# A change to a kernel

A Trainium2 kernel in raw Bass. Each change is traced through the code before it is run; then its result is given, and at the end why.

## The inputs

From the reference program:

~~~python
D_MODEL = 1024
BATCH = 1
SEQ = 512
DEPTH = 1
CHUNK = 64
MIX_WIDTH = D_MODEL
GM_WIDTH = MIX_WIDTH // 2
GM_BLOCK = 128
GM_GROUPS = 4
GM_CH = GM_WIDTH // GM_GROUPS
MLA_HEADS = 8
QK_NOPE = 64
QK_ROPE = 32
QK_DIM = QK_NOPE + QK_ROPE
V_DIM = 64
MLA_WIDTH = MLA_HEADS * V_DIM
Q_LORA = 384
KV_LORA = 256
ROPE_THETA = 10000.0
Q_BLOCK = 128
IN_COLS = 2 * GM_WIDTH + Q_LORA + KV_LORA + QK_ROPE
N_EXPERTS = 64
TOP_K = 8
N_GROUPS = 8
TOPK_GROUPS = 4
EXPERT_FF = 256
SHARED_FF = 256
ROUTED_SCALE = 2.5
EXPERT_BLOCK = 8
EPS = 1e-6
kernel_name = "hybrid_gmlp_mla_moe_adaln_trunk"
_drawn_inputs = setup_inputs
def setup_inputs(seed: int = 0) -> dict:
    key = jax.random.key(seed)
    ks = jax.random.split(key, 32)
    L, D = DEPTH, D_MODEL
    def nrm(k, shape, scale):
        return jax.random.normal(k, shape, dtype=jnp.float32) * scale
    def gain(k, shape):
        return 1.0 + 0.02 * jax.random.normal(k, shape, dtype=jnp.float32)
    offset = jax.random.randint(ks[2], (BATCH, 1), 0, 256, dtype=jnp.int32) * CHUNK
    positions = offset + jnp.arange(SEQ, dtype=jnp.int32)[None, :]
    return {
        "x": nrm(ks[0], (BATCH, SEQ, D), 1.0),
        "c": nrm(ks[1], (BATCH, D), 1.0),
        "positions": positions,
        "norm_mix_g": gain(ks[3], (L, D)),
        "norm_ffn_g": gain(ks[4], (L, D)),
        "w_ada": nrm(ks[5], (L, D, 6 * D), 0.5 * D ** -0.5),
        "b_ada": nrm(ks[6], (L, 6 * D), 0.02),
        "w_in": nrm(ks[7], (L, D, IN_COLS), D ** -0.5),
        "gm_ln_g": gain(ks[8], (L, GM_GROUPS, GM_CH)),
        "gm_ln_b": nrm(ks[9], (L, GM_GROUPS, GM_CH), 0.02),
        "gm_ws": nrm(ks[10], (L, GM_GROUPS, GM_BLOCK, GM_BLOCK), GM_BLOCK ** -0.5),
        "gm_bs": gain(ks[11], (L, GM_GROUPS, GM_BLOCK)),
        "q_a_g": gain(ks[12], (L, Q_LORA)),
        "w_q_up": nrm(ks[13], (L, Q_LORA, MLA_HEADS * QK_DIM), Q_LORA ** -0.5),
        "kv_a_g": gain(ks[14], (L, KV_LORA)),
        "w_kv_up": nrm(ks[15], (L, KV_LORA, MLA_HEADS * (QK_NOPE + V_DIM)), KV_LORA ** -0.5),
        "q_norm_g": gain(ks[16], (L, QK_DIM)),
        "k_norm_g": gain(ks[17], (L, QK_DIM)),
        "out_norm_g": gain(ks[18], (L, MIX_WIDTH)),
        "w_out": nrm(ks[19], (L, MIX_WIDTH, D), MIX_WIDTH ** -0.5),
        "w_router": nrm(ks[20], (L, D, N_EXPERTS), D ** -0.5),
        "router_bias": nrm(ks[21], (L, N_EXPERTS), 0.01),
        "w_exp_gate": nrm(ks[22], (L, N_EXPERTS, D, EXPERT_FF), D ** -0.5),
        "w_exp_up": nrm(ks[23], (L, N_EXPERTS, D, EXPERT_FF), D ** -0.5),
        "w_exp_down": nrm(ks[24], (L, N_EXPERTS, EXPERT_FF, D), EXPERT_FF ** -0.5),
        "w_sh_gate": nrm(ks[25], (L, D, SHARED_FF), D ** -0.5),
        "w_sh_up": nrm(ks[26], (L, D, SHARED_FF), D ** -0.5),
        "w_sh_down": nrm(ks[27], (L, SHARED_FF, D), SHARED_FF ** -0.5),
    }
def setup_inputs(seed=0):
    import zlib
    import numpy as np
    out = dict(_drawn_inputs(seed))
    spreads = {}
    factors = {'norm_mix_g': 4.232,
     'gm_ln_g': 27.906,
     'gm_ln_b': 32.392,
     'gm_bs': 23.117,
     'q_a_g': 8.0,
     'kv_a_g': 4.703,
     'q_norm_g': 5.923,
     'k_norm_g': 8.0,
     'out_norm_g': 3.948,
     'norm_ffn_g': 2.926}
    for name, (base, spread) in spreads.items():
        noise = np.random.default_rng([zlib.crc32(name.encode()), seed]).standard_normal(out[name].shape)
        drawn = base * np.exp(spread * noise) if base else spread * noise
        out[name] = __import__('jax').numpy.asarray(drawn.astype(out[name].dtype))
    for name, factor in factors.items():
        out[name] = (out[name] * factor).astype(out[name].dtype)
    return out
~~~

## The kernel

This version passes the check below. Parts that the changes do not touch are left out, as marked.

~~~python
from contextlib import ExitStack
import numpy as np
import concourse.bass as bass
from concourse import mybir
F32 = mybir.dt.float32
F32R = mybir.dt.float32r
I32 = mybir.dt.int32
ALU = mybir.AluOpType
ACT = mybir.ActivationFunctionType
AX = mybir.AxisListType
P = 128
KB = 1024
# ... lines 13 to 25 left out
def trunk_kernel(nc, a, out):
    S, D = a["x"].shape[1:]
    T = S // P
    C = D // P
    GW = a["gm_ln_g"].shape[1] * a["gm_ln_g"].shape[2]
    GG, GB = a["gm_ws"].shape[1:3]
    QL, KL = a["q_a_g"].shape[1], a["kv_a_g"].shape[1]
    QC, KC = QL // P, KL // P
    QD = a["q_norm_g"].shape[1]
    H = a["w_q_up"].shape[2] // QD
    KVD = a["w_kv_up"].shape[2] // H
# ... lines 37 to 39 left out
    RH = ROPE // 2
    IN = a["w_in"].shape[2]
    LAT = IN - 2 * GW
    NE, _, FF = a["w_exp_gate"].shape[1:]
    FC = FF // P
# ... lines 45 to 53 stand in the diff
    inv_freq = (1.0 / (np.float32(ROPE_THETA) ** (np.arange(0, ROPE, 2, dtype=np.float32) / np.float32(ROPE)))).astype(np.float32)
    h2_dram = nc.dram_tensor("h2_rows", [S, D + NE], F32).ap()
    out_rows = out.rearrange("b s d -> (b s) d")
    with ExitStack() as ctx:
# ... lines 58 to 60 left out
        def at(name, kb, shape, dt=F32):
            return nc.alloc_sbuf_tensor_at(name, shape, dt, offset=base + int(kb * KB))
        def sem(name):
            return ctx.enter_context(nc.semaphore(name))
# ... lines 65 to 80 stand in the diff
        w_q = at("w_q_sb", 126, [P, QC, H * QD])
        w_kv = at("w_kv_sb", 135, [P, KC, H * KVD])
        q = at("q_sb", 96, [P, T, H, QD])
        k = at("k_sb", 108, [P, T, H, QD])
# ... lines 85 to 111 left out
        gffn = at("gffn", 124, [P, D])
# ... lines 113 to 135 left out
        HC = C // 2
# ... lines 137 to 163 left out
        place = [186.0]
        def small(name, shape, dt=F32):
            t = at(name, place[0], shape, dt)
            place[0] += -(-int(np.prod(shape[1:])) // 8) / 32
            assert place[0] <= 207, name
            return t
        ident = small("ident", [P, P])
        ones = small("ones", [P, P])
# ... lines 172 to 175 left out
        part = small("part", [P, 1])
        backward = small("backward", [P, T])
        epsc = small("epsc", [P, 1])
# ... lines 179 to 186 stand in the diff
        latss = small("latss", [P, T, 2])
        qkss = small("qkss", [P, 2, T, H])
        oss = small("oss", [P, T, 2])
        xeT_high.append(at("xeT_high1", place[0], [P, C, P], F32R))
        xeT_low.append(at("xeT_low1", place[0] + 4, [P, C, P], F32R))
# ... lines 192 to 198 stand in the diff
        kva_g = small("kva_g", [P, KC])
        qn_g = small("qn_g", [P, QD])
        kn_g = small("kn_g", [P, QD])
# ... lines 202 to 205 left out
        ang = small("ang", [P, T, RH])
        turns = small("turns", [P, T, RH])
        cos = small("cos", [P, T, RH])
        sin = small("sin", [P, T, RH])
# ... lines 210 to 212 left out
        slots = [small(f"slots{i}", [P, 2]) for i in range(4)]
        list_i = small("list_i", [P, 2 * MAXX], I32)
        list_f = small("list_f", [P, 2 * MAXX])
# ... lines 216 to 229 stand in the diff
            "up_mm", "up_ok", "sq_ok", "ssq_ok", "qstd_ok", "ang_ok", "trig_ok", "qk_ok", "qkT_tr", "qkT_ok"))
        (s_mm, nmax_ok, exp_ok, pT_tr, pT_ok, av_mm, o_ok, mix_v, oss_ok, ostd_ok, orstd_ok, mix_ok, mixT_tr, out_mm,
         x1_ok, ss2_ok, std2_ok, h2_ok, st_h2, h2T_tr, h2T_ok, rt_mm, sco_ok, selm_ok, pos_mm, lmat_ok, list_mm,
         list_ok) = (sem(n) for n in (
# ... lines 234 to 236 left out
        flip_set, key_ok, key_tr, found_ok, found_tr, foundT_ok, flip_mm, src_ok, wts_ok, st_w, w_ok = (sem(n) for n in (
            "flip_set", "key_ok", "key_tr", "found_ok", "found_tr", "foundT_ok", "flip_mm", "src_ok", "wts_ok", "st_w", "w_ok"))
        (sgu_mm, ssilu_ok, shw_ok, shT_tr, shT_ok, sd_mm, sh_ok) = (sem(n) for n in (
            "sgu_mm", "ssilu_ok", "shw_ok", "shT_tr", "shT_ok", "sd_mm", "sh_ok"))
        ld_gu = [[sem(f"ld_gu{half}_{i}") for i in range(2)] for half in range(2)]
        ld_d = [sem("ld_d0"), sem("ld_d1")]
        ld_xe = [sem(f"ld_xe{i}") for i in range(4)]
        gu_high_ok = [sem("gu_high0_ok"), sem("gu_high1_ok")]
        gu_low_ok = [sem("gu_low0_ok"), sem("gu_low1_ok")]
        (d_high_ok, d_low_ok, xe_high_ok, xe_low_ok, hwT_high_ok, hwT_low_ok, gu_mm0, st_y, bias_zero, wup_high_ok, wup_ok, latT_low_ok, wout_high_ok, wout_ok, mixT_high_ok, mixT_low_ok) = (sem(n) for n in (
            "d_high_ok", "d_low_ok", "xe_high_ok", "xe_low_ok", "hwT_high_ok", "hwT_low_ok", "gu_mm0", "st_y", "bias_zero", "wup_high_ok", "wup_ok", "latT_low_ok", "wout_high_ok", "wout_ok", "mixT_high_ok", "mixT_low_ok"))
        (oh_ok, idx_mm, idx_ok, xeT_tr, gu_mm, silu_ok, hw_ok, hwT_tr, d_mm,
         oute_ok, st_x, posx_ok) = (sem(n) for n in (
# ... lines 250 to 269 left out
        apart_sem = {"sp": sem("sp_apart"), "pool": sem("pool_apart")}
# ... lines 271 to 281 left out
        def extra_blocks(eng, step):
            eng.wait_ge(list_ok, 2)
            n = eng.value_load(nextra[0:1, 0:1], min_val=0, max_val=MAXX)
            with eng.If(n > 0):
                with eng.Fori(0, n) as i:
# ... lines 287 to 293 stand in the diff
        w_ada_v = a["w_ada"][0].rearrange("(p c) n -> p c n", c=C)
        def bcast(ap, n):
            return ap.rearrange("l n -> (l n)").unsqueeze(0).to_broadcast([P, n])
        lat_cuts = [(n0, min(n0 + BANK, LAT)) for n0 in range(0, LAT, BANK)]
# ... lines 298 to 303 left out
        ups = [(w_q_high[:], w_q_low[:], w_q[:])] + [(w_kv_high[c][:], w_kv_low[:, c], w_kv[:, c]) for c in range(KC)]
        block = ctx.enter_context(nc.Block())
        @block.sync
# ... lines 307 to 337 stand in the diff
            sp.wait_ge(proj_mm, U0 + T)
            sp.dma_start(w_out[:, 0:C // 2], w_out_v[:, 0:C // 2]).then_inc(ld_wout[0], 16)
            sp.dma_start(w_r[:], a["w_router"][0].rearrange("(p c) n -> p c n", c=C)).then_inc(ld["wr"], 16)
            sp.wait_ge(qk_ok, 2)
            sp.dma_start(gffn[:], bcast(a["norm_ffn_g"], D)).then_inc(ld["gffn"], 16)
            for t in range(T - 1):
                sp.wait_ge(h2_ok, t + 1)
                sp.dma_start(h2_dram[t * P:(t + 1) * P, 0:D], h2[:, t]).then_inc(st_h2, 16)
            sp.wait_ge(out_mm, 2 * T)
            for dst, name in ((ws_g, "w_sh_gate"), (ws_u, "w_sh_up")):
                sp.dma_start(dst[:], a[name][0].rearrange("(p c) n -> p c n", c=C)).then_inc(ld["wsh"], 16)
            sp.wait_ge(h2_ok, T)
            sp.dma_start(h2_dram[(T - 1) * P:T * P, 0:D], h2[:, T - 1]).then_inc(st_h2, 16)
            sp.dma_start(ws_d[:], a["w_sh_down"][0].rearrange("(p c) n -> p c n", c=FC)).then_inc(ld["wsd"], 16)
            def load_gate_up(e, i, half):
                for m, w in enumerate(("w_exp_gate", "w_exp_up")):
                    src = a[w][0, bass.ds(e, 1)].rearrange("o (p c) n -> p (o c) n", c=C)[:, half * HC:(half + 1) * HC, :]
                    sp.dma_start(w_gu[half][i][:, m], src).then_inc(ld_gu[half][i], 16)
            def load_down(e, i):
                src = a["w_exp_down"][0, bass.ds(e, 1)].rearrange("o (p c) n -> p (o c) n", c=FC)
                for j in range(FC):
                    sp.dma_start(w_d[i][:, j], src[:, j]).then_inc(ld_d[i], 16)
# ... lines 360 to 384 left out
        def _(pool):
            pool.memset(ones[:], 1.0).then_inc(consts, 1)
            pool.memset(epsc[:], EPS).then_inc(consts, 1)
            pool.wait_ge(consts, 2)
            pool.affine_select(out=ident[:], in_=ones[:], compare_op=ALU.is_equal, fill=0.0, base=0, pattern=[[-1, P]], channel_multiplier=1).then_inc(consts, 1)
            pool.iota(tok[:], pattern=[[P, T]], base=0, channel_multiplier=1, allow_small_or_imprecise_dtypes=True).then_inc(consts, 1)
            for i in range(RH):
                last = pool.memset(freq[:, i:i + 1], float(inv_freq[i]))
            last.then_inc(consts, 1)
            pool.affine_select(out=tri[:], in_=ones[:], compare_op=ALU.is_gt, fill=0.0, base=0, pattern=[[1, P]], channel_multiplier=-1).then_inc(consts, 1)
            pool.affine_select(out=gtri[:], in_=ones[:, 0:N_GROUPS ** 2].rearrange("p (a b) -> p a b", a=N_GROUPS), compare_op=ALU.is_gt, fill=0.0, base=0,
                               pattern=[[1, N_GROUPS], [-1, N_GROUPS]], channel_multiplier=0).then_inc(consts, 1)
# ... lines 397 to 411 stand in the diff
                if n % 2 == 0:
                    pool.wait_ge(ld_wout[i // 2], 16)
                if n == 2:
# ... lines 415 to 420 left out
            pool.affine_select(out=flip[:], in_=ones[:], compare_op=ALU.is_equal, fill=0.0, base=1 - P, pattern=[[1, P]], channel_multiplier=1).then_inc(flip_set, 1)
            pool.iota(eblk[:, 0], pattern=[[0, 3], [1, NE]], base=0, channel_multiplier=0, allow_small_or_imprecise_dtypes=True)
            pool.iota(eblk[:, 1], pattern=[[P, 3], [0, NE]], base=P, channel_multiplier=0, allow_small_or_imprecise_dtypes=True).then_inc(pool_step, 1)
# ... lines 424 to 429 left out
            def scatter(rows, i):
                apart(pool, "pool")
                pool.indirect_dma_start(out_rows, bass.IndirectOffsetOnAxis(ap=rows, axis=0), oute[i][:], None,
                                        bounds_check=last_row, oob_is_err=False, compute_op=ALU.add).then_inc(st_y, 16)
            pool.wait_ge(wts_ok, 1)
            pool.dma_start(h2_dram.rearrange("(t p) d -> p t d", p=P)[:, :, D:D + NE], wts[:]).then_inc(st_w, 16)
# ... lines 436 to 464 left out
        @block.tensor
        def _(pe):
            def three_passes(dst, xh, xl, wh, wl, start, stop):
# ... lines 468 to 531 stand in the diff
                ada_sum(ADA_FIRST + T + t)
            pe.wait_ge(latn_ok, 1)
            pe.wait_ge(proj_ok, V0 + T)
            for c in range(QC + KC):
                for t in range(T):
                    src = lat[:, t, c:QL:QC] if c < QC else lat[:, t, QL + c - QC:QL + KL:KC]
                    last = pe.transpose(bank[2 + c][:, t * P:(t + 1) * P], src, ident[:])
# ... lines 539 to 552 stand in the diff
                        last = three_passes(bank[i % 8][:, 0:n1 - n0], latT_high[:, c0 + c, tokens], latT_low[c0 + c][:, tokens], wh, wl, c == 0, c == cn - 1)
                    last.then_inc(up_mm, 1)
            pe.wait_ge(ld["wu"], 16)
# ... lines 556 to 568 left out
            pe.wait_ge(proj_ok, U0 + T)
            head_transposes(0, q)
            pe.wait_ge(v_ok, 1)
            for g in range(GG):
                pe.matmul(bank[(7, 0, 1, 6)[g]][:], ws_raw[:, g, :], v[:, :, g * P:(g + 1) * P], start=True, stop=True).then_inc(gate_mm, 1)
            head_transposes(1, k)
            pe.wait_ge(qkT_ok, 4 * T)
            pe.wait_ge(gate_ok, GG)
            def scores(i):
# ... lines 578 to 580 left out
                pe.matmul(bank[i % NSB][:, 0:(t + 1) * P], qT[0:QD, hd, t * P:(t + 1) * P], kT[0:QD, hd, 0:(t + 1) * P], start=True, stop=True).then_inc(s_mm, 1)
# ... lines 582 to 707 left out
            pe.wait_ge(ld["wsh"], 32)
# ... lines 709 to 723 left out
            pe.wait_ge(ld["wsd"], 16)
# ... lines 725 to 729 left out
            pe.transpose(bank[1][:, 0:P], found[:], ident[:]).then_inc(found_tr, 1)
# ... lines 731 to 745 left out
            pe.matmul(bank[6][:, 0:2 * MAXX], ones[0:MAXX, :], lmat[0:MAXX], start=True, stop=True).then_inc(list_mm, 1)
# ... lines 747 to 760 left out
                gate_up(0, n, n)
                hidden_T(0, n)
                down(n)
# ... lines 764 to 772 stand in the diff
                (ln_b[:], bcast(a["gm_ln_b"].rearrange("l g c -> l (g c)"), GW)),
                (bsT[:], a["gm_bs"].rearrange("l g t -> t (l g)")),
                (qa_g[:], a["q_a_g"].rearrange("l (p c) -> p (l c)", c=QC)),
                (kva_g[:], a["kv_a_g"].rearrange("l (p c) -> p (l c)", c=KC)),
                (qn_g[:], bcast(a["q_norm_g"], QD)),
                (kn_g[:], bcast(a["k_norm_g"], QD)),
                (on_g[:], a["out_norm_g"].rearrange("l (p c) -> p (l c)", c=C)),
                (rbias[:], bcast(a["router_bias"], NE)),
            ]
# ... lines 782 to 814 stand in the diff
            act.wait_ge(lrstd_ok, 1)
            for t in range(T):
                for s, (n0, n1) in enumerate(((0, QL), (QL, QL + KL))):
                    last = act.activation(lat[:, t, n0:n1], lat[:, t, n0:n1], ACT.Copy, scale=latss[:, t, s:s + 1])
            last.then_inc(latn_ok, 1)
            act.wait_ge(ld["wq"], 32)
            act.wait_ge(proj_mm, V0)
            for high, _, whole in ups:
                act.copy(high, whole).then_inc(wup_high_ok, 1)
            def gelu(dst, i, t):
                act.wait_ge(proj_mm, i + 1)
                act.activation(dst[:, t, :], bank[2 + i % 4][:, 0:GW], ACT.Gelu).then_inc(proj_ok, 1)
            for t in range(T):
                gelu(v, V0 + t, t)
                copy_mod(ADA_FIRST + T + t)
            for c in range(QC + KC):
                act.wait_ge(latT_tr, c + 1)
# ... lines 832 to 838 stand in the diff
            act.wait_ge(kpe_ok, T)
            HH = H // 2
            for t in range(T):
                for m in range(4):
                    i = 4 * t + m
                    act.wait_ge(up_mm, i + 1)
                    if m < 2:
                        act.copy(q[:, t, m * HH:(m + 1) * HH, :], bank[i % 8][:, 0:HH * QD].rearrange("p (h d) -> p h d", h=HH)).then_inc(up_ok, 1)
                    else:
                        src = bank[i % 8][:].rearrange("p (h d) -> p h d", h=HH)
                        act.copy(k[:, t, (m - 2) * HH:(m - 1) * HH, 0:NOPE], src[:, :, 0:NOPE])
                        act.copy(vv[:, t, (m - 2) * HH:(m - 1) * HH, :], src[:, :, NOPE:KVD]).then_inc(up_ok, 1)
                for s, z in enumerate((q, k)):
# ... lines 852 to 854 left out
                    act.activation(sq[:, s], z[:, t], ACT.Square).then_inc(sq_ok, 1)
            act.wait_ge(ssq_ok, 2 * T)
            act.activation(qkss[:], qkss[:], ACT.Sqrt, bias=epsc[:], scale=1.0 / QD).then_inc(qstd_ok, 1)
            act.wait_ge(g1_ok, 1)
            for t in range(T):
                gelu(u, U0 + t, t)
            for i in range(4 * T):
# ... lines 862 to 864 left out
                if s and r == 0:
                    act.wait_ge(gate_ok, GG)
                act.copy((qT, kT)[s][0:QD, half * 4:half * 4 + 4, t * P:(t + 1) * P], bank[2 + i % 4][0:QD, :].rearrange("p (h n) -> p h n", h=4)).then_inc(qkT_ok, 1)
            def exponential(i):
# ... lines 869 to 872 left out
                act.activation(prob[i % NPB][:, 0:(t + 1) * P], bank[i % NSB][:, 0:(t + 1) * P], ACT.Exp, bias=nmax[:, t, hd:hd + 1],
                               accum_out=den[:, t, hd:hd + 1]).then_inc(exp_ok, 1)
            def prob_copy(i):
# ... lines 876 to 879 left out
                act.copy(probT[i % NPB][:, 0:(t + 1) * P], bank[NSB + i % NTB][:, 0:(t + 1) * P]).then_inc(pT_ok, 1)
# ... lines 881 to 886 left out
            act.activation(oss[:], oss[:], ACT.Sqrt, bias=epsc[:], scale=1.0 / GW).then_inc(ostd_ok, 1)
# ... lines 888 to 891 left out
            for c in range(C):
                act.wait_ge(mixT_tr, c + 1)
                act.activation(mixT_high[:, c, :], bank[c % 6][:], ACT.Copy, scale=on_g[:, c:c + 1]).then_inc(mixT_high_ok, 1)
# ... lines 895 to 999 left out
        def _(dve):
            steps = [0]
            def link(ins):
# ... lines 1003 to 1010 stand in the diff
            link(dve.tensor_tensor(ang[:], posf[:].unsqueeze(2).to_broadcast([P, T, RH]), freq[:].unsqueeze(1).to_broadcast([P, T, RH]), ALU.mult))
            link(dve.tensor_scalar(turns[:], ang[:], float(1.0 / (2 * np.pi)), MAGIC, ALU.mult, ALU.add))
            link(dve.tensor_scalar(turns[:], turns[:], -MAGIC, None, ALU.add))
            for piece in TWO_PI:
                link(dve.scalar_tensor_tensor(ang[:], turns[:], -piece, ang[:], ALU.mult, ALU.add))
# ... lines 1016 to 1069 stand in the diff
            for c in range(QC + KC):
                dve.wait_ge(latT_ok, c + 1)
                gain = qa_g[:, c:c + 1] if c < QC else kva_g[:, c - QC:c - QC + 1]
                dve.scalar_tensor_tensor(latT_low[c][:], bank[2 + c][:], gain, latT_high[:, c, :].bitcast(F32), ALU.mult, ALU.subtract).then_inc(latT_low_ok, 1)
            for t in range(T):
                dve.wait_ge(proj_ok, V0 + t + 1)
# ... lines 1076 to 1083 left out
            dve.wait_ge(ld["small"], 16 * NSMALL)
# ... lines 1085 to 1090 left out
            dve.tensor_tensor(v[:], v[:], ln_b[:].unsqueeze(1).to_broadcast([P, T, GW]), ALU.add).then_inc(v_ok, 1)
            link(dve.tensor_scalar(qn_g[:], qn_g[:], scale, None, ALU.mult))
            for i in range(2 * T):
                t, s = divmod(i, 2)
                dve.wait_ge(sq_ok, i + 1)
                dve.tensor_reduce(qkss[:, s, t, :], sq[:, s], AX.X, ALU.add).then_inc(ssq_ok, 1)
            dve.wait_ge(qstd_ok, 1)
            link(dve.reciprocal(qkss[:], qkss[:]))
            dve.wait_ge(trig_ok, 2)
            dve.wait_ge(ssq_ok, 2 * T)
            for s, (z, gain) in enumerate(((q, qn_g), (k, kn_g))):
# ... lines 1102 to 1115 left out
                dve.tensor_tensor(z2, rt[2][:], rt[3][:], ALU.add).then_inc(qk_ok, 1)
                dve.wait_ge(qk_ok, s + 1)
            dve.wait_ge(proj_ok, U0 + T)
            for g in range(GG):
                dve.wait_ge(gate_mm, g + 1)
                dve.scalar_tensor_tensor(mixed[:, :, g * P:(g + 1) * P], bank[(7, 0, 1, 6)[g]][:].rearrange("p (t n) -> p t n", t=T), bsT[:, g:g + 1],
                                         u[:, :, g * P:(g + 1) * P], ALU.add, ALU.mult).then_inc(gate_ok, 1)
# ... lines 1123 to 1127 left out
            def outputs(t):
                dve.wait_ge(av_mm, (t + 1) * H)
                link(dve.reciprocal(den[:, t, :], den[:, t, :]))
                dve.tensor_tensor(mixed[:, t, GW:D].rearrange("p (h d) -> p h d", h=H), bank[6 + t % 2][:].rearrange("p (h d) -> p h d", h=H),
                                  den[:, t, :].unsqueeze(2).to_broadcast([P, H, VD]), ALU.mult).then_inc(o_ok, 1)
# ... lines 1133 to 1139 left out
            dve.wait_ge(gate_ok, GG)
# ... lines 1141 to 1146 left out
            dve.reciprocal(oss[:], oss[:]).then_inc(orstd_ok, 1)
            dve.wait_ge(orstd_ok, 1)
            for t in range(T):
                last = dve.tensor_scalar(mixed[:, t, 0:GW], mixed[:, t, 0:GW], oss[:, t, 0:1], None, ALU.mult)
            last.then_inc(mix_v, 1)
            for c in range(C):
# ... lines 1153 to 1159 stand in the diff
                for m in range(2):
                    i = 2 * t + m
                    cols = slice(m * BANK, (m + 1) * BANK)
                    dve.wait_ge(out_mm, i + 1)
                    dve.tensor_tensor(xtmp[:, cols], bank[i % 4][:], mod[:, GATE1, cols], ALU.mult).then_inc(x1_ok, 1)
                    dve.wait_ge(x1_ok, i + 1)
                    link(dve.tensor_tensor(x[:, t, cols], x[:, t, cols], xtmp[:, cols], ALU.add))
                dve.tensor_tensor_reduce(h2[:, t], x[:, t], x[:, t], 1.0, 0.0, ALU.mult, ALU.add, ss[:, t:t + 1]).then_inc(ss2_ok, 1)
            def norm2(t):
# ... lines 1169 to 1171 left out
                dve.tensor_tensor(h2[:, t], h2[:, t], mod[:, SH2], ALU.add).then_inc(h2_ok, 1)
# ... lines 1173 to 1205 left out
            dve.tensor_tensor(keys[:].rearrange("p s h e -> p h s e"), selm[:].rearrange("p (h s) e -> p h s e", h=2),
                              backward[:].rearrange("p (h s) -> p h s", h=2).unsqueeze(3).to_broadcast([P, 2, 2, NE]), ALU.mult).then_inc(key_ok, 1)
# ... lines 1208 to 1210 left out
            dve.scalar_tensor_tensor(wts[:], comb[:], ROUTED_SCALE, wsum[:].unsqueeze(2).to_broadcast([P, T, NE]), ALU.mult, ALU.mult).then_inc(wts_ok, 1)
# ... lines 1212 to 1271 left out
            for r in range(P // 8):
                best = found[:, 8 * r:8 * r + 8]
                now = bank[0][:, 0:2 * P] if r == 0 else left[:]
                ins = dve.max(best, now)
# ... lines 1276 to 1299 left out
            pos = bank[6][:, 0:T * NE].rearrange("p (t e) -> p t e", t=T)
# ... lines 1301 to 1378 left out
~~~

## The check

Each version is built for the chip and then run in the instruction-level simulator with its race detector on. The run must end, and the outputs must be finite and agree with the reference within bounds. A version can fail by a data race, a semaphore race, a deadlock, NaN or inf, wrong values, a read of memory that it has not written, or a refusal by the build. The simulator fills memory that was never written with NaN and refuses most reads of bytes that still belong to an earlier tile.

## Change 1, to the kernel above

~~~diff
--- before.py
+++ after.py
@@ -45,9 +45,8 @@
     EG = NE // N_GROUPS
     BANK = 512
     ADA = a["w_ada"].shape[2] // BANK
-    ADA_PE = (0, 2)
-    ADA_DVE = tuple(j for j in range(ADA) if j not in ADA_PE)
     ADA_FIRST = 4
+    HK = C // 2
     MAXX = 32
     NSMALL = 9
     scale = float(QD) ** -0.5
@@ -65,16 +64,17 @@
         bank = [ctx.enter_context(nc.psum_tensor(f"bank{i}", [P, BANK], F32)) for i in range(8)]
         x = at("x_sb", 0, [P, T, D])
         mod = at("mod_rows", 16, [P, 6, D])
-        SH1, G1, GATE1, SH2, G2, GATE2 = range(6)
+        GATE1, SH2, G2, GATE2 = 2, 3, 4, 5
         w_u = at("w_u_sb", 40, [P, C, GW])
         w_v = at("w_v_sb", 56, [P, C, GW])
         w_lat = at("w_lat_sb", 72, [P, C, LAT])
-        ada_w = [at(f"ada_w{i}", kb, [P, C, BANK]) for i, kb in enumerate((94, 110, 167, 40))]
+        ada_w = [at(f"ada_w{i}", kb, [P, C, BANK]) for i, kb in enumerate((94, 110, 40))]
         h = at("h_sb", 126, [P, T, D])
         hT = at("hT", 143, [P, C, S])
-        cbc = at("cbc", 159, [P, C, P])
-        gmix = at("gmix", 163, [P, D])
-        bias0 = [at(f"bias0_{i}", 163 + 2 * i, [P, BANK]) for i in range(2)]
+        first_w = [at(f"first_w{i}", kb, [P, HK, D]) for i, kb in enumerate((94, 110, 167, 40))]
+        acc_sh1 = at("acc_sh1", 159, [P, D])
+        acc_g1 = at("acc_g1", 28, [P, D])
+        bias0 = [at(f"bias0_{i}", kb, [P, BANK]) for i, kb in enumerate((163, 165, 16))]
         u = at("u_sb", 159, [P, T, GW])
         v = at("v_sb", 167, [P, T, GW])
         lat = at("lat_sb", 175, [P, T, LAT])
@@ -179,8 +179,7 @@
         freq = small("freq", [P, RH])
         cT = small("cT", [P, C])
         cact = small("cact", [P, C])
-        b_ada = small("b_ada_rows", [P, BANK])
-        acc = [small(f"ada_acc{i}", [P, BANK]) for i in range(2)]
+        acc = [small(f"ada_acc{i}", [P, BANK]) for i in range(3)]
         ss = small("ss", [P, T])
         lnst = small("lnst", [P, T * GG, 6])
         lnmv = small("lnmv", [P, T * GG, 2])
@@ -192,7 +191,7 @@
         ln_g = small("ln_g", [P, GW])
         ln_b = small("ln_b", [P, GW])
         ws_raw = small("ws_raw", [P, GG, GB])
-        lsq = at("lsq", place[0], [P, QL])
+        lsq = at("lsq", 18, [P, QL])
         ws_low = small("ws_low", [P, GG, GB])
         bsT = small("bsT", [P, GG])
         qa_g = small("qa_g", [P, QC])
@@ -216,14 +215,18 @@
         nextra = small("nextra", [P, 1], I32)
         cnt = small("cnt", [P, NE])
         posx = small("posx", [P, T])
-        ld = {n: sem("ld_" + n) for n in ("x", "c", "bada", "pos", "gmix", "gffn", "small", "ws", "wlat", "wv", "wu", "wq", "wr", "wsh", "wsd")}
-        ld_ada = [sem(f"ld_ada{i}") for i in range(4)]
+        gmix_col = small("gmix_col", [P, C])
+        b_col = [small("b_sh1_col", [P, C]), small("b_g1_col", [P, C])]
+        sh1_col = small("sh1_col", [P, C])
+        g1_col = small("g1_col", [P, C])
+        ld = {n: sem("ld_" + n) for n in ("x", "c", "pos", "gmix", "gffn", "small", "ws", "wlat", "wv", "wu", "wq", "wr", "wsh", "wsd")}
+        ld_ada = [sem(f"ld_ada{i}") for i in range(3)]
+        ld_first = [ld_ada[0], ld_ada[1], sem("ld_first2"), ld_ada[2], sem("ld_first3")]
         ld_wout = [sem("ld_wout0"), sem("ld_wout1")]
-        ld_bias = [sem("ld_bias0"), sem("ld_bias1")]
-        (consts, dve_step, pool_step, silu_c, cbc_ok, ada_pe, ada_dve, acc_ok, ada_mm, mod_ok, g1_ok,
-         g2_ok, ss_ok, std_ok, h_ok, hT_tr, hT_ok, wsT_tr, wsT_ok, proj_mm, proj_ok) = (sem(n) for n in (
-            "consts", "dve_step", "pool_step", "silu_c", "cbc_ok", "ada_pe", "ada_dve", "acc_ok", "ada_mm",
-            "mod_ok", "g1_ok", "g2_ok", "ss_ok", "std_ok", "h_ok", "hT_tr", "hT_ok", "wsT_tr", "wsT_ok", "proj_mm", "proj_ok"))
+        (consts, dve_step, pool_step, silu_c, rs_ok, col_ok, col_mm, ada_dve, acc_ok, ada_mm, mod_ok, g1_ok,
+         g2_ok, ss_ok, std_ok, h_ok, hT_tr, hT_raw, hT_ok, wsT_tr, wsT_ok, proj_mm, proj_ok) = (sem(n) for n in (
+            "consts", "dve_step", "pool_step", "silu_c", "rs_ok", "col_ok", "col_mm", "ada_dve", "acc_ok", "ada_mm",
+            "mod_ok", "g1_ok", "g2_ok", "ss_ok", "std_ok", "h_ok", "hT_tr", "hT_raw", "hT_ok", "wsT_tr", "wsT_ok", "proj_mm", "proj_ok"))
         (stats_ok, vstats_ok, vstd_ok, lstd_ok, lrstd_ok, latn_ok, latT_tr, latT_ok, v_ok, gate_mm, gate_ok, kpe_ok, up_mm, up_ok, sq_ok,
          ssq_ok, qstd_ok, ang_ok, trig_ok, qk_ok, qkT_tr, qkT_ok) = (sem(n) for n in (
             "stats_ok", "vstats_ok", "vstd_ok", "lstd_ok", "lrstd_ok", "latn_ok", "latT_tr", "latT_ok", "v_ok", "gate_mm", "gate_ok", "kpe_ok",
@@ -287,7 +290,8 @@
                     step(i)
             return n
         def ada_buffer(j):
-            return (j, 16) if j < ADA_FIRST else (j % 2, 16 * (j // 2))
+            n = j - ADA_FIRST
+            return n % 3, 32 * (n // 3 + 1) + 16
         def shared_banks(t):
             return ((3, 2), (3, 2), (4, 5), (4, 5))[t]
         x_dram = a["x"].rearrange("b (t p) d -> p (b t) d", p=P)
@@ -307,31 +311,31 @@
         def _(sp):
             sp.dma_start(cT[:], a["c"].rearrange("b (p c) -> p (b c)", c=C)).then_inc(ld["c"], 16)
             w_in_v = a["w_in"][0].rearrange("(p c) n -> p c n", c=C)
-            for j in range(ADA):
+            for n in range(ADA_FIRST):
+                s, k0 = divmod(n, 2)
+                src = w_ada_v[:, k0 * HK:(k0 + 1) * HK, s * D:(s + 1) * D]
+                if n < ADA_FIRST - 1:
+                    sp.dma_start(first_w[n][:], src).then_inc(ld_first[n], 16)
+                else:
+                    for c in range(0, HK, 2):
+                        sp.dma_start(first_w[n][:, c:c + 2], src[:, c:c + 2]).then_inc(ld_first[n + c // 2], 16)
+                if n == 0:
+                    sp.dma_start(x[:], x_dram).then_inc(ld["x"], 16)
+            sp.dma_start(w_lat[:], w_in_v[:, :, 2 * GW:]).then_inc(ld["wlat"], 16)
+            sp.wait_ge(bias_zero, 1)
+            for j in range(ADA_FIRST, ADA):
                 i, _ = ada_buffer(j)
-                if j >= ADA_FIRST:
-                    before = j - ADA_FIRST if j < ADA_FIRST + 2 else j - 2
-                    if before in ADA_PE:
-                        sp.wait_ge(ada_pe, ADA_PE.index(before) + 1)
-                    else:
-                        sp.wait_ge(ada_dve, ADA_DVE.index(before) + 1)
+                sp.wait_ge(ada_dve, (1, 2, 4)[i] if j < ADA_FIRST + 3 else j - 2)
                 sp.dma_start(ada_w[i][:], w_ada_v[:, :, j * BANK:(j + 1) * BANK]).then_inc(ld_ada[i], 16)
-                if j == 1:
-                    sp.dma_start(x[:], x_dram).then_inc(ld["x"], 16)
-                if j == ADA_FIRST - 1:
-                    sp.dma_start(w_lat[:], w_in_v[:, :, 2 * GW:]).then_inc(ld["wlat"], 16)
-                if j == ADA_FIRST + 1:
-                    sp.wait_ge(bias_zero, 1)
-                for b in {ADA_FIRST + 1: (ADA_FIRST, ADA_FIRST + 1)}.get(j, (j,) if j > ADA_FIRST + 1 else ()):
-                    sp.dma_start(bias0[b % 2][0:1, :], a["b_ada"][:, b * BANK:(b + 1) * BANK]).then_inc(ld_bias[b % 2], 16)
-                if j == ADA_FIRST + 1:
+                sp.dma_start(bias0[i][0:1, :], a["b_ada"][:, j * BANK:(j + 1) * BANK]).then_inc(ld_ada[i], 16)
+                if j == ADA_FIRST + 2:
                     sp.dma_start(w_v[:], w_in_v[:, :, GW:2 * GW]).then_inc(ld["wv"], 16)
-                    sp.wait_ge(ada_dve, 2)
-                    sp.dma_start(w_u[:], w_in_v[:, :, 0:GW]).then_inc(ld["wu"], 16)
                 if j == ADA_FIRST + 4:
                     sp.wait_ge(hT_tr, 2 * T)
                     sp.dma_start(w_q[:], a["w_q_up"][0].rearrange("(p c) n -> p c n", c=QC)).then_inc(ld["wq"], 16)
                     sp.dma_start(w_kv[:], a["w_kv_up"][0].rearrange("(p c) n -> p c n", c=KC)).then_inc(ld["wq"], 16)
+            sp.wait_ge(ada_dve, ADA)
+            sp.dma_start(w_u[:], w_in_v[:, :, 0:GW]).then_inc(ld["wu"], 16)
             w_out_v = a["w_out"][0].rearrange("(p c) n -> p c n", c=C)
             sp.wait_ge(up_mm, 4 * T)
             sp.dma_start(w_out[:, C // 2:C], w_out_v[:, C // 2:C]).then_inc(ld_wout[1], 16)
@@ -397,15 +401,15 @@
             pool.iota(iota[:], pattern=[[1, P]], base=0, channel_multiplier=0, allow_small_or_imprecise_dtypes=True).then_inc(consts, 1)
             pool.iota(backward[:], pattern=[[-P, T]], base=int(LAST), channel_multiplier=-1, allow_small_or_imprecise_dtypes=True).then_inc(consts, 1)
             pool.iota(part[:], pattern=[[0, 1]], base=0, channel_multiplier=1, allow_small_or_imprecise_dtypes=True).then_inc(consts, 1)
+            pool.memset(bias0[0][:], 0.0)
+            pool.memset(bias0[1][:], 0.0)
+            pool.memset(bias0[2][:], 0.0).then_inc(bias_zero, 1)
             pool.wait_ge(ld["ws"], 16)
             pool.affine_select(out=ws_low[:], in_=ws_raw[:], compare_op=ALU.is_ge, fill=0.0, base=0, pattern=[[0, GG], [-1, GB]], channel_multiplier=1).then_inc(consts, 1)
-            pool.wait_ge(g1_ok, 1)
-            pool.memset(bias0[0][:], 0.0)
-            pool.memset(bias0[1][:], 0.0).then_inc(bias_zero, 1)
             for t in range(T):
                 pool.wait_ge(proj_ok, (t + 1) * NL)
                 if t == 0:
-                    pool.wait_ge(ada_dve, len(ADA_DVE))
+                    pool.wait_ge(ada_dve, ADA)
                 pool.tensor_copy(k[:, t, :, NOPE:QD], lat[:, t, QL + KL:LAT].unsqueeze(1).to_broadcast([P, H, ROPE])).then_inc(kpe_ok, 1)
             pool.wait_ge(up_mm, 4 * T)
             for n, i in enumerate((2, 3, 0, 1)):
@@ -468,64 +472,55 @@
                 pe.matmul(dst, xh, wh, start=start, stop=False)
                 pe.matmul(dst, xh, wl, start=False, stop=False)
                 return pe.matmul(dst, xl, wh, start=False, stop=stop)
-            def bias_row(j):
-                pe.matmul(bank[j % 2][:], ident[0:ADA, j:j + 1].to_broadcast([ADA, P]), b_ada[0:ADA, :], start=False, stop=True).then_inc(ada_mm, 1)
-            pe.wait_ge(consts, 3)
-            pe.wait_ge(cbc_ok, 1)
-            pe.wait_ge(ld["bada"], 16)
+            def column_sums(s):
+                acc_s = (acc_sh1, acc_g1)[s]
+                pe.wait_ge(col_ok, s + 1)
+                for c in range(C):
+                    last = pe.matmul(bank[s][:, c:c + 1], acc_s[:, c::C], ones[:, 0:1], start=True, stop=True)
+                last.then_inc(col_mm, 1)
             def ada_sum(j):
-                n = ADA_DVE.index(j)
+                n = j - ADA_FIRST
                 pe.wait_ge(acc_ok, n + 1)
-                if j >= 2:
-                    pe.wait_ge(mod_ok, j - 1)
-                if j < ADA_FIRST:
-                    pe.matmul(bank[j % 2][:], ones[:], acc[n % 2][:], start=True, stop=False)
-                    bias_row(j)
-                else:
-                    pe.matmul(bank[j % 2][:], ones[:], acc[n % 2][:], start=True, stop=True).then_inc(ada_mm, 1)
-            for j in range(ADA_FIRST):
-                if j == 2:
-                    pe.wait_ge(consts, 11)
-                    for g in range(GG):
-                        last = pe.transpose(bank[2][:, g * GB:(g + 1) * GB], ws_low[:, g, :], ident[:])
-                    last.then_inc(wsT_tr, 1)
-                if j in ADA_DVE:
-                    ada_sum(j)
-                    continue
-                buf, loads = ada_buffer(j)
-                pe.wait_ge(ld_ada[buf], loads)
-                if j >= 2:
-                    pe.wait_ge(mod_ok, j - 1)
-                for c in range(C):
-                    last = pe.matmul(bank[j % 2][:], cbc[:, c, :], ada_w[buf][:, c, :], start=(c == 0), stop=False)
-                last.then_inc(ada_pe, 1)
-                bias_row(j)
+                if n >= 2:
+                    pe.wait_ge(mod_ok, n - 1)
+                pe.matmul(bank[j % 2][:], ones[:], acc[n % 3][:], start=True, stop=True).then_inc(ada_mm, 1)
             def h_transposes(t):
                 pe.wait_ge(h_ok, t + 1)
                 for half in range(2):
                     i = 2 * t + half
-                    if i >= 2:
-                        pe.wait_ge(hT_ok, i - 1)
+                    if i >= 4:
+                        pe.wait_ge(hT_raw, i - 3)
                     for c4 in range(4):
-                        last = pe.transpose(bank[6 + half][:, c4 * P:(c4 + 1) * P], h[:, t, half * 4 + c4::C], ident[:])
+                        last = pe.transpose(bank[4 + i % 4][:, c4 * P:(c4 + 1) * P], h[:, t, half * 4 + c4::C], ident[:])
                     last.then_inc(hT_tr, 1)
             def projection(i, t, w, n0, n1):
                 if i >= 4:
                     pe.wait_ge(proj_ok, i - 3)
                 for c in range(C):
+                    if i == 0:
+                        pe.wait_ge(hT_ok, c + 1)
                     last = pe.matmul(bank[2 + i % 4][:, 0:n1 - n0], hT[:, c, t * P:(t + 1) * P], w[:, c, n0:n1], start=(c == 0), stop=(c == C - 1))
                 last.then_inc(proj_mm, 1)
+            pe.wait_ge(consts, 3)
             h_transposes(0)
             h_transposes(1)
+            column_sums(0)
+            h_transposes(2)
+            h_transposes(3)
+            column_sums(1)
             pe.wait_ge(ld["wlat"], 16)
-            pe.wait_ge(wsT_ok, 1)
-            for t in range(T):
-                pe.wait_ge(hT_ok, 2 * t + 2)
+            pe.wait_ge(hT_raw, 2 * T)
+            for t in range(T):
                 for m, (n0, n1) in enumerate(lat_cuts):
                     projection(t * NL + m, t, w_lat, n0, n1)
-                if t + 2 < T:
-                    h_transposes(t + 2)
-                ada_sum(ADA_FIRST + t)
+                    if t and m == 0:
+                        ada_sum(ADA_FIRST + t - 1)
+                if t == 2:
+                    pe.wait_ge(consts, 11)
+                    for g in range(GG):
+                        last = pe.transpose(bank[6][:, g * GB:(g + 1) * GB], ws_low[:, g, :], ident[:])
+                    last.then_inc(wsT_tr, 1)
+            ada_sum(ADA_FIRST + T - 1)
             pe.wait_ge(ld["wv"], 16)
             for t in range(T):
                 projection(V0 + t, t, w_v, 0, GW)
@@ -539,14 +534,15 @@
                 last.then_inc(latT_tr, 1)
             pe.wait_ge(wup_ok, 1 + KC)
             pe.wait_ge(latT_low_ok, QC + KC)
-            pe.wait_ge(mod_ok, ADA)
-            HQ, HK = H // 2 * QD, H // 2 * KVD
+            pe.wait_ge(mod_ok, ADA - ADA_FIRST)
+            pe.wait_ge(wsT_ok, 1)
+            HQ, HV = H // 2 * QD, H // 2 * KVD
             for t in range(T):
                 for m in range(4):
                     i = 4 * t + m
                     if i >= 8:
                         pe.wait_ge(up_ok, i - 7)
-                    c0, cn, n0, n1 = (0, QC, m * HQ, (m + 1) * HQ) if m < 2 else (QC, KC, (m - 2) * HK, (m - 1) * HK)
+                    c0, cn, n0, n1 = (0, QC, m * HQ, (m + 1) * HQ) if m < 2 else (QC, KC, (m - 2) * HV, (m - 1) * HV)
                     tokens = slice(t * P, (t + 1) * P)
                     for c in range(cn):
                         wh, wl = (w_q_high[:, c, n0:n1], w_q_low[:, c, n0:n1]) if m < 2 else (w_kv_high[c][:, n0:n1], w_kv_low[:, c, n0:n1])
@@ -764,9 +760,40 @@
             extra_blocks(pe, extra)
         @block.scalar
         def _(act):
-            act.dma_start(b_ada[0:ADA, :], a["b_ada"].rearrange("l (j n) -> (l j) n", n=BANK)).then_inc(ld["bada"], 16)
             act.dma_start(posi[:], a["positions"].rearrange("b (t p) -> p (b t)", p=P), allow_slow_non_contiguous=True).then_inc(ld["pos"], 16)
-            act.dma_start(gmix[:], bcast(a["norm_mix_g"], D)).then_inc(ld["gmix"], 16)
+            act.dma_start(gmix_col[:], a["norm_mix_g"].rearrange("l (p c) -> p (l c)", c=C)).then_inc(ld["gmix"], 16)
+            for s in range(2):
+                act.dma_start(b_col[s][:], a["b_ada"][:, s * D:(s + 1) * D].rearrange("l (p c) -> p (l c)", c=C)).then_inc(ld["gmix"], 16)
+            act.wait_ge(ld["c"], 16)
+            act.activation(cact[:], cT[:], ACT.Silu).then_inc(silu_c, 1)
+            def copy_mod(j):
+                act.wait_ge(ada_mm, j - ADA_FIRST + 1)
+                act.copy(mod[:, j // 2, j % 2 * BANK:(j % 2 + 1) * BANK], bank[j % 2][:]).then_inc(mod_ok, 1)
+            act.wait_ge(ld["x"], 16)
+            for t in range(T):
+                last = act.activation(h[:, t], x[:, t], ACT.Square, accum_out=ss[:, t:t + 1])
+            last.then_inc(ss_ok, 1)
+            act.wait_ge(ss_ok, 1)
+            act.wait_ge(consts, 2)
+            act.activation(ss[:], ss[:], ACT.Sqrt, bias=epsc[:], scale=1.0 / D).then_inc(std_ok, 1)
+            act.wait_ge(rs_ok, 1)
+            def normed(t):
+                act.activation(h[:, t], x[:, t], ACT.Copy, scale=ss[:, t:t + 1]).then_inc(h_ok, 1)
+            def hT_copy(t):
+                for half in range(2):
+                    act.wait_ge(hT_tr, 2 * t + half + 1)
+                    act.copy(hT[:, half * 4:half * 4 + 4, t * P:(t + 1) * P], bank[4 + (2 * t + half) % 4][:].rearrange("p (c n) -> p c n", c=4)).then_inc(hT_raw, 1)
+            normed(0)
+            normed(1)
+            normed(2)
+            hT_copy(0)
+            normed(3)
+            hT_copy(1)
+            hT_copy(2)
+            hT_copy(3)
+            act.wait_ge(ang_ok, 1)
+            act.activation(sin[:], ang[:], ACT.Sin).then_inc(trig_ok, 1)
+            act.activation(cos[:], turns[:], ACT.Sin).then_inc(trig_ok, 1)
             act.dma_start(ws_raw[:], a["gm_ws"].rearrange("l g t s -> t (l g) s")).then_inc(ld["ws"], 16)
             smalls = [
                 (ln_g[:], bcast(a["gm_ln_g"].rearrange("l g c -> l (g c)"), GW)),
@@ -782,33 +809,14 @@
             assert len(smalls) == NSMALL
             for dst, src in smalls:
                 act.dma_start(dst, src, allow_slow_non_contiguous=True).then_inc(ld["small"], 16)
-            act.wait_ge(ld["c"], 16)
-            act.activation(cact[:], cT[:], ACT.Silu).then_inc(silu_c, 1)
-            act.wait_ge(ang_ok, 1)
-            act.activation(sin[:], ang[:], ACT.Sin).then_inc(trig_ok, 1)
-            act.activation(cos[:], turns[:], ACT.Sin).then_inc(trig_ok, 1)
-            def copy_mod(j):
-                act.wait_ge(ada_mm, j + 1)
-                act.copy(mod[:, j // 2, j % 2 * BANK:(j % 2 + 1) * BANK], bank[j % 2][:]).then_inc(mod_ok, 1)
-            act.wait_ge(ss_ok, 1)
-            act.wait_ge(consts, 2)
-            act.activation(ss[:], ss[:], ACT.Sqrt, bias=epsc[:], scale=1.0 / D).then_inc(std_ok, 1)
-            for j in range(ADA_FIRST):
-                copy_mod(j)
-            def hT_copy(t):
-                for half in range(2):
-                    act.wait_ge(hT_tr, 2 * t + half + 1)
-                    act.copy(hT[:, half * 4:half * 4 + 4, t * P:(t + 1) * P], bank[6 + half][:].rearrange("p (c n) -> p c n", c=4)).then_inc(hT_ok, 1)
-            hT_copy(0)
-            hT_copy(1)
             for t in range(T):
                 for m, (n0, n1) in enumerate(lat_cuts):
                     i = t * NL + m
                     act.wait_ge(proj_mm, i + 1)
                     act.copy(lat[:, t, n0:n1], bank[2 + i % 4][:, 0:n1 - n0]).then_inc(proj_ok, 1)
-                if t + 2 < T:
-                    hT_copy(t + 2)
-                copy_mod(ADA_FIRST + t)
+                    if t and m == 0:
+                        copy_mod(ADA_FIRST + t - 1)
+            copy_mod(ADA_FIRST + T - 1)
             act.wait_ge(stats_ok, 1)
             act.activation(latss[:, :, 0], latss[:, :, 0], ACT.Sqrt, bias=epsc[:], scale=1.0 / QL).then_inc(lstd_ok, 1)
             act.activation(latss[:, :, 1], latss[:, :, 1], ACT.Sqrt, bias=epsc[:], scale=1.0 / KL).then_inc(lstd_ok, 1)
@@ -832,7 +840,7 @@
                 gain = qa_g[:, c:c + 1] if c < QC else kva_g[:, c - QC:c - QC + 1]
                 if c == 0:
                     act.wait_ge(ld["small"], 16 * NSMALL)
-                    act.wait_ge(ada_dve, len(ADA_DVE))
+                    act.wait_ge(ada_dve, ADA)
                 act.activation(latT_high[:, c, :], bank[2 + c][:], ACT.Copy, scale=gain).then_inc(latT_ok, 1)
             act.wait_ge(vstats_ok, 1)
             act.activation(lnmv[:, :, 1], lnmv[:, :, 1], ACT.Sqrt, bias=epsc[:]).then_inc(vstd_ok, 1)
@@ -1003,8 +1011,27 @@
                 steps[0] += 1
                 ins.then_inc(dve_step, 1)
                 dve.wait_ge(dve_step, steps[0])
+            def first_block(n):
+                s, k0 = divmod(n, 2)
+                acc_s, w = (acc_sh1, acc_g1)[s], first_w[n]
+                for c in range(HK):
+                    kc = k0 * HK + c
+                    if n < ADA_FIRST - 1 and c == 0:
+                        dve.wait_ge(ld_first[n], 16)
+                    elif n == ADA_FIRST - 1 and c % 2 == 0:
+                        dve.wait_ge(ld_first[n + c // 2], 16)
+                    if kc == 0:
+                        ins = dve.tensor_scalar(acc_s[:], w[:, c, :], cact[:, kc:kc + 1], None, ALU.mult)
+                    else:
+                        ins = dve.scalar_tensor_tensor(acc_s[:], w[:, c, :], cact[:, kc:kc + 1], acc_s[:], ALU.mult, ALU.add)
+                    if kc < C - 1:
+                        link(ins)
+                if k0:
+                    ins.then_inc(col_ok, 1)
+                    dve.wait_ge(col_ok, s + 1)
+                dve.engine_nop().then_inc(ada_dve, 1)
             dve.wait_ge(silu_c, 1)
-            dve.tensor_copy(cbc[:], cact[:].unsqueeze(2).to_broadcast([P, C, P])).then_inc(cbc_ok, 1)
+            first_block(0)
             dve.wait_ge(ld["pos"], 16)
             dve.wait_ge(consts, 5)
             link(dve.tensor_copy(posf[:], posi[:]))
@@ -1016,54 +1043,54 @@
             link(dve.tensor_scalar(ang[:], ang[:], PI_BELOW, -PI_BELOW, ALU.min, ALU.max))
             link(dve.scalar_tensor_tensor(turns[:], ang[:], -1.0, ang[:], ALU.mult, ALU.max))
             dve.tensor_scalar(turns[:], turns[:], -1.0, float(np.pi / 2), ALU.mult, ALU.add).then_inc(ang_ok, 1)
+            dve.wait_ge(std_ok, 1)
+            dve.reciprocal(ss[:], ss[:]).then_inc(rs_ok, 1)
+            for n in range(1, ADA_FIRST):
+                first_block(n)
+            dve.wait_ge(ld["gmix"], 48)
+            dve.wait_ge(col_mm, 1)
+            dve.tensor_tensor(sh1_col[:], bank[0][:, 0:C], b_col[0][:], ALU.add)
+            dve.wait_ge(col_mm, 2)
+            link(dve.tensor_tensor(g1_col[:], bank[1][:, 0:C], b_col[1][:], ALU.add))
+            dve.scalar_tensor_tensor(g1_col[:], g1_col[:], 1.0, gmix_col[:], ALU.add, ALU.mult).then_inc(g1_ok, 1)
+            dve.wait_ge(g1_ok, 1)
+            dve.wait_ge(hT_raw, 2 * T)
+            for c in range(C):
+                dve.tensor_scalar(hT[:, c, :], hT[:, c, :], g1_col[:, c:c + 1], sh1_col[:, c:c + 1], ALU.mult, ALU.add).then_inc(hT_ok, 1)
             def ada_block(j):
-                n = ADA_DVE.index(j)
+                n = j - ADA_FIRST
                 buf, loads = ada_buffer(j)
                 dve.wait_ge(ld_ada[buf], loads)
-                if n >= 2:
-                    dve.wait_ge(ada_mm, ADA_DVE[n - 2] + 1)
+                if n >= 3:
+                    dve.wait_ge(ada_mm, n - 2)
                 w = ada_w[buf]
-                if j < ADA_FIRST:
-                    link(dve.tensor_scalar(acc[n % 2][:], w[:, 0, :], cact[:, 0:1], None, ALU.mult))
-                else:
-                    dve.wait_ge(ld_bias[j % 2], 16 * ((j - ADA_FIRST) // 2 + 1))
-                    link(dve.scalar_tensor_tensor(acc[n % 2][:], w[:, 0, :], cact[:, 0:1], bias0[j % 2][:], ALU.mult, ALU.add))
+                link(dve.scalar_tensor_tensor(acc[n % 3][:], w[:, 0, :], cact[:, 0:1], bias0[buf][:], ALU.mult, ALU.add))
                 for c in range(1, C):
-                    ins = dve.scalar_tensor_tensor(acc[n % 2][:], w[:, c, :], cact[:, c:c + 1], acc[n % 2][:], ALU.mult, ALU.add)
+                    ins = dve.scalar_tensor_tensor(acc[n % 3][:], w[:, c, :], cact[:, c:c + 1], acc[n % 3][:], ALU.mult, ALU.add)
                     if c < C - 1:
                         link(ins)
                 ins.then_inc(acc_ok, 1)
                 dve.wait_ge(acc_ok, n + 1)
                 dve.engine_nop().then_inc(ada_dve, 1)
-            ada_block(1)
-            dve.wait_ge(ld["x"], 16)
-            for t in range(T):
-                last = dve.tensor_tensor_reduce(h[:, t], x[:, t], x[:, t], 1.0, 0.0, ALU.mult, ALU.add, ss[:, t:t + 1])
-            last.then_inc(ss_ok, 1)
-            dve.wait_ge(std_ok, 1)
-            link(dve.reciprocal(ss[:], ss[:]))
-            dve.wait_ge(wsT_tr, 1)
-            dve.tensor_copy(ws_raw[:], bank[2][:].rearrange("p (g n) -> p g n", g=GG)).then_inc(wsT_ok, 1)
-            ada_block(3)
-            dve.wait_ge(mod_ok, ADA_FIRST)
-            dve.wait_ge(ld["gmix"], 16)
-            dve.scalar_tensor_tensor(mod[:, G1], mod[:, G1], 1.0, gmix[:], ALU.add, ALU.mult).then_inc(g1_ok, 1)
-            dve.wait_ge(g1_ok, 1)
-            for t in range(T):
-                link(dve.scalar_tensor_tensor(h[:, t], x[:, t], ss[:, t:t + 1], mod[:, G1], ALU.mult, ALU.mult))
-                dve.tensor_tensor(h[:, t], h[:, t], mod[:, SH1], ALU.add).then_inc(h_ok, 1)
-            for t in range(T):
-                ada_block(ADA_FIRST + t)
+            def lat_sums(t):
                 dve.wait_ge(proj_ok, NL * (t + 1))
                 link(dve.tensor_tensor_reduce(lsq[:, 0:QL], lat[:, t, 0:QL], lat[:, t, 0:QL], 1.0, 0.0, ALU.mult, ALU.add, latss[:, t, 0:1]))
                 last = dve.tensor_tensor_reduce(lsq[:, 0:KL], lat[:, t, QL:QL + KL], lat[:, t, QL:QL + KL], 1.0, 0.0, ALU.mult, ALU.add, latss[:, t, 1:2])
                 if t < T - 1:
                     link(last)
-            last.then_inc(stats_ok, 1)
+                else:
+                    last.then_inc(stats_ok, 1)
+            ada_block(ADA_FIRST)
+            for t in range(T):
+                ada_block(ADA_FIRST + 1 + t)
+                lat_sums(t)
+                if t == 2:
+                    dve.wait_ge(wsT_tr, 1)
+                    dve.tensor_copy(ws_raw[:], bank[6][:].rearrange("p (g n) -> p g n", g=GG)).then_inc(wsT_ok, 1)
             dve.wait_ge(lstd_ok, 2)
             dve.reciprocal(latss[:], latss[:]).then_inc(lrstd_ok, 1)
-            for t in range(T):
-                ada_block(ADA_FIRST + T + t)
+            for j in range(ADA_FIRST + T + 1, ADA):
+                ada_block(j)
             for i, (high, low, whole) in enumerate(ups):
                 dve.wait_ge(wup_high_ok, i + 1)
                 dve.tensor_tensor(low, whole, high.bitcast(F32), ALU.subtract).then_inc(wup_ok, 1)
@@ -1153,7 +1180,7 @@
                 dve.wait_ge(mixT_high_ok, c + 1)
                 dve.scalar_tensor_tensor(mixT_low[:, c, :], bank[c % 6][:], on_g[:, c:c + 1], mixT_high[:, c, :].bitcast(F32), ALU.mult, ALU.subtract).then_inc(mixT_low_ok, 1)
             dve.wait_ge(ld["gffn"], 16)
-            dve.wait_ge(mod_ok, ADA)
+            dve.wait_ge(mod_ok, ADA - ADA_FIRST)
             dve.scalar_tensor_tensor(mod[:, G2], mod[:, G2], 1.0, gffn[:], ALU.add, ALU.mult).then_inc(g2_ok, 1)
             dve.wait_ge(g2_ok, 1)
             def residual(t):
~~~

### Trace

1. Hunks in order.
 - Constants: `ADA_PE`/`ADA_DVE` go, `HK = C // 2` is added.
 - Layout: `ada_w` at 94/110/40 KiB; new `first_w`, `acc_sh1` (159), `acc_g1` (28), a third `bias0` (16); `cbc` and `gmix` go.
 - Smalls: `b_ada` out, a third `acc` in, `lsq` moved to 18, five [P, C] columns added.
 - Semaphores: `rs_ok`, `col_ok`, `col_mm`, `hT_raw`, `ld_first*` added; `cbc_ok`, `ada_pe`, `ld_bias`, `bada` removed.
 - `ada_buffer`, SP loads and Pool memsets are rewritten.
 - PE: column sums, transposes through banks 4 to 7, ws transposes in bank 6.
 - ACT: squares, `normed`, `hT_copy` moved ahead.
 - DVE: `first_block`, hT scaled in place, `ada_block`/`lat_sums` reordered.
 - Waits on `mod_ok` and `ada_dve` are renumbered.

2. Layout. A `first_w` takes 4*1024*4 = 16 KiB: 94-110, 110-126, 167-183, 40-56. `acc_sh1` is 159-163, `bias0` is 163-165, 165-167 and 16-18, `lsq` 18-19.5, `acc_g1` 28-32. `mod` spans 16-40, one row per 4 KiB. Rows 0 and 1 (16-24) are now unwritten, because `copy_mod` starts at j=4, row 2. `bias0[2]` and `lsq` share that gap without touching.

3. Could `acc_g1` be overwritten by mod row 3 (j=6,7) early? `copy_mod(6)` waits `ada_mm` 3, incremented by PE after `column_sums(1)`. The Trainium skill (TensorE page) has matmuls complete in program order, so the read is over.

4. Smalls space. `b_ada` leaves with 2 KiB and the third `acc` adds 2 KiB. The five columns add 5*32 = 160 bytes. `lsq` never advanced `place`. Lines 172-175, 202-205 and 210-212 are left out, so the total against 207 cannot be formed; this small growth stays an open point.

5. Load counts. `first_w[0]` and `first_w[1]` increment `ld_ada[0]`, `ld_ada[1]` to 16. `first_w[3]` splits: c=0 on `ld_first[3]` = `ld_ada[2]`, c=2 on `ld_first[4]`. DVE waits the same entries. Then j=4 (buffer 0) brings weights and bias, 16 to 48, and `loads` = 32*1+16 = 48. j=7 gives 80, j=10 gives 112. Each wait is for the full sum, so partial arrivals cannot satisfy it.

6. Buffer reuse. j=4,5,6 wait `ada_dve` 1, 2, 4: `first_block` 0, 1 and 3 have finished with 94, 110 and 40. j=7 waits 5, the count after `ada_block(4)`; j=11 waits 9, after `ada_block(8)`, same buffer 1. The total is 4+8 = 12 = `ADA`. Pool zeroes all three bias rows before `bias_zero`, SP waits for it, and DVE gets the order through the load semaphore.

7. First blocks. `link` covers kc 0 to 6; kc 7 increments `col_ok` and is waited. Blocks 0 and 2 end at kc 3, already linked. The following `engine_nop` therefore reports finished reads. `cact` is covered by `silu_c`.

8. Column layout. `acc_s[:, c::C]` gives output partition m the sum for d = 8m+c. `h[:, t, half * 4 + c4::C]` puts d = 8p+c at hT partition p, chunk c. `gmix_col` and `b_col` use `l (p c) -> p (l c)`, the same mapping. The (1+scale)*gmix factor and the added shift reproduce the old row arithmetic after transpose. The new column DMAs lack `allow_slow_non_contiguous`, yet `cT` is loaded with the identical pattern and a contiguous inner run of 8.

9. Norm path. ACT waits `ld["x"]`, writes squares to `h` with `accum_out` into `ss`, waits `ss_ok` and then `consts` 2, takes the root; DVE reciprocates, `rs_ok` returns. `normed(t)` rewrites h after `ss_ok`. The removed DVE wait on x: its later reads of x follow `std_ok`, which follows ACT's wait, so the order survives.

10. Transposes. i=0..3 use banks 4,5,6,7; i=4 waits `hT_raw` 1, i=7 waits 4. ACT issues normed 0,1,2, copy 0, normed 3: no wait closes a cycle. PE at `column_sums(0)` needs DVE `first_block(1)`, which waits for `std_ok` and a load and needs nothing from PE. Fine.

11. In-place scaling. DVE waits `hT_raw` 8 and `g1_ok`, then writes chunk c, and projection 0 waits `hT_ok` c+1 per chunk. `sh1_col` has no increment of its own. The linked `g1_col` behind it and the `g1_ok` wait follow on the same strict FIFO engine, so its completion is covered. Both pointer scalars are fp32, and the VectorE page requires a pair to have the same dtype.

12. Banks 0 and 1. DVE reads column sums there; `ada_sum(4)` waits `acc_ok` 1, produced later on DVE. j=6 waits `mod_ok` 1 (bank 0 copied), j=11 waits 6 (j=9 copied). `acc[n % 3]` at n=3 waits `ada_mm` 1. Projections in 2 to 5 start after `hT_raw` 8, so ACT has left banks 4 and 5.

13. Bank 6. Is the ws transpose overwritten by latT chunk 4 (`bank[2 + c]`, c=4) before DVE copies it? That PE write waits `latn_ok`, ACT waits `lrstd_ok`, and DVE issues that after the t=2 copy. Closed. `ws_raw` is rewritten only after Pool's read, through `consts` 11 and `wsT_tr`; PE waits `wsT_ok` before the gate.

14. Interleaving for deadlock. PE t=1,m=0 runs `ada_sum(4)`, for which DVE needs nothing from that trip. t=2 runs sum 5 (block before `lat_sums(0)`); t=3 runs sum 6 (block 6 after `proj_ok` 2). DVE block 7 needs `ada_mm` 1, block 8 needs 2; both precede the projections it later waits for. The ws DMA is queued by ACT before its first `proj_mm` wait, so `consts` 11 arrives. Block 11 needs `ada_mm` 5, sum 8 after V projection 0. `ada_dve` 12 is reached before `w_u` is needed.

15. Later overlays. `lat` (175-185.5) and `v` cover `first_w[2]`, but follow `hT_ok`. `u` (159-167) covers `acc_sh1` and two biases; its projection waits `w_u`, issued after `ada_dve` 12. `w_q`/`w_kv` (126-143) wait `hT_tr` 8. q and k writes wait `ada_dve` 12. `w_q_high` placement is in left-out lines.

16. `HK` now means 4 everywhere; the PE's local use is renamed `HV` in each printed place.

17. No fault follows from the printed lines. The riskiest new access is the DVE in-place write of hT between ACT's copies and PE's reads, closed by `dve.wait_ge(hT_raw, 2 * T)` and the per-chunk `hT_ok` wait. The residual doubt is the 160-byte growth. The forecast is a pass.

Verdict before the run: it passes the check (chance of passing: 85 in 100).

### Result

The version passed the check.

## Why change 1 passed

A near version failed with a semaphore race:

~~~text
SemaphoreRace: DVE (I-4228) waits for semaphore $116 ld_ada2 >= 16, which can be met by SP (I-243) (incremented it to 16) and also by SP (I-244) (incremented it to 32): on hardware the wait may pass after either.
~~~

From that version to this one:

~~~diff
--- before.py
+++ after.py
@@ -192,5 +192,5 @@
         ln_b = small("ln_b", [P, GW])
         ws_raw = small("ws_raw", [P, GG, GB])
-        lsq = at("lsq", place[0], [P, QL])
+        lsq = at("lsq", 18, [P, QL])
         ws_low = small("ws_low", [P, GG, GB])
         bsT = small("bsT", [P, GG])
@@ -222,5 +222,5 @@
         ld = {n: sem("ld_" + n) for n in ("x", "c", "pos", "gmix", "gffn", "small", "ws", "wlat", "wv", "wu", "wq", "wr", "wsh", "wsd")}
         ld_ada = [sem(f"ld_ada{i}") for i in range(3)]
-        ld_first = [ld_ada[0], ld_ada[1], sem("ld_first2"), ld_ada[2]]
+        ld_first = [ld_ada[0], ld_ada[1], sem("ld_first2"), ld_ada[2], sem("ld_first3")]
         ld_wout = [sem("ld_wout0"), sem("ld_wout1")]
         (consts, dve_step, pool_step, silu_c, rs_ok, col_ok, col_mm, ada_dve, acc_ok, ada_mm, mod_ok, g1_ok,
@@ -292,5 +292,5 @@
         def ada_buffer(j):
             n = j - ADA_FIRST
-            return n % 3, 32 * (n // 3 + 1) + (16, 16, 32)[n % 3]
+            return n % 3, 32 * (n // 3 + 1) + 16
         def shared_banks(t):
             return ((3, 2), (3, 2), (4, 5), (4, 5))[t]
@@ -319,5 +319,5 @@
                 else:
                     for c in range(0, HK, 2):
-                        sp.dma_start(first_w[n][:, c:c + 2], src[:, c:c + 2]).then_inc(ld_first[n], 16)
+                        sp.dma_start(first_w[n][:, c:c + 2], src[:, c:c + 2]).then_inc(ld_first[n + c // 2], 16)
                 if n == 0:
                     sp.dma_start(x[:], x_dram).then_inc(ld["x"], 16)
@@ -1020,5 +1020,5 @@
                         dve.wait_ge(ld_first[n], 16)
                     elif n == ADA_FIRST - 1 and c % 2 == 0:
-                        dve.wait_ge(ld_first[n], 8 * c + 16)
+                        dve.wait_ge(ld_first[n + c // 2], 16)
                     if kc == 0:
                         ins = dve.tensor_scalar(acc_s[:], w[:, c, :], cact[:, kc:kc + 1], None, ALU.mult)
~~~

The easiest place to break is the fourth first block, `first_w[3]`, which arrives as two DMAs so that DVE can start on chunks 0 and 1 early. In the near version both went on `ld_first[n]`, which is `ld_ada[2]`, and DVE waited `8 * c + 16`: 16 at c=0, 32 at c=2. Nothing ordered the completions of the two transfers. The message says exactly this: I-4228 waits for `ld_ada2 >= 16`, which I-243 or I-244 can meet.

The deciding rule is in the message and in the Trainium skill's DMA page: completion is not FIFO per issuing engine, and two DMAs in flight on one semaphore make a lower count ambiguous.

Here `then_inc(ld_first[n + c // 2], 16)` puts the c=0 part on `ld_ada[2]` and the c=2 part on `ld_first3`. DVE waits 16 on each, so only one increment can meet each wait. `ada_buffer` drops its extra 16 for buffer 2, since `ld_ada[2]` now starts from 16 instead of 32. The later weights and bias rows do share `ld_ada[i]`, but DVE waits for their full sum, 48 for j=4, 5 and 6, and the next pair is gated by `ada_dve`.

On a chip. No chip run of this version is shown, and a pass in the simulator leaves that open.

The trace in hindsight. The forecast was right. Step 5 decided it: it follows the split onto `ld_first[3]` and `ld_first[4]`, recounts 16 to 48, then 80 and 112 for buffer 0, and states that partial arrivals cannot satisfy a full-sum wait. Step 6 supplies the `ada_dve` gates that keep later pairs apart. Step 17 names the in-place hT write as riskiest, while the near run broke at the split load that step 5 had closed. The open doubt in step 4, the 160-byte growth with left-out small tiles, is settled by the build. Step 15 left the placement of `w_q_high` to unseen lines; the run reported no fault there.

To carry over. When a load is split so that its consumer can start on the first part, check that each part in flight has its own semaphore, that the wait takes the full sum, or that each increment the wait does not count is ordered after the wait or after the increments it counts, and recount every later threshold on a semaphore that is reused.
